# A change to a kernel

A Trainium2 kernel in Tile. Each change is traced through the code before it is run; then its result is given, and at the end why.

## The inputs

From the reference program:

~~~python
D_MODEL = 1024
BATCH = 1
SEQ = 256
DEPTH = 2
CHUNK = 64
Q_BLOCK = 128
MEM_LEN = 256
GMLP_BLOCK = 128
A_GROUPS = 4
A_CH = 128
A_WIDTH = A_GROUPS * A_CH
B_HEADS = 4
B_HEAD_DIM = 128
B_WIDTH = B_HEADS * B_HEAD_DIM
C_HEADS = 4
C_QK_DIM = 64
C_V_DIM = 2 * C_QK_DIM
C_WIDTH = C_HEADS * C_V_DIM
D_GROUPS = 8
D_WIDTH = 512
CONV_W = 3
EVEN_IN = 2 * A_WIDTH + 3 * B_WIDTH + B_HEADS
ODD_IN = 2 * (2 * C_HEADS * C_QK_DIM) + C_WIDTH + 3 * D_WIDTH
EVEN_MIX = A_WIDTH + B_WIDTH
ODD_MIX = C_WIDTH + D_WIDTH
M_HEADS = 4
M_HEAD_DIM = D_MODEL // M_HEADS
D_FF = 2816
N_EXPERTS = 8
TOP_K = 2
D_FF_EXPERT = 3584
REL_BUCKETS = 32
REL_MAX_DIST = 128
EPS = 1e-6
N_EVEN = (DEPTH + 1) // 2
N_ODD = DEPTH // 2
kernel_name = 'hybrid_streaming_encoder_gmlp_fox_diffattn_shortconv_moe'
~~~

The reference program's inputs, by name, type and shape:

~~~text
x: float32 [1, 256, 1024]
mem: float32 [1, 256, 1024]
norm_mix: float32 [2, 1024]
norm_mem_q: float32 [2, 1024]
norm_mem_kv: float32 [2, 1024]
norm_ffn: float32 [2, 1024]
norm_final: float32 [1024]
even_w_in: float32 [1, 1024, 2564]
fox_b_f: float32 [1, 4]
gmlp_v_gain: float32 [1, 512]
gmlp_w_s: float32 [1, 4, 128, 128]
gmlp_b_s: float32 [1, 4, 128]
even_w_out: float32 [1, 1024, 1024]
odd_w_in: float32 [1, 1024, 3072]
diff_lambda_q1: float32 [1, 64]
diff_lambda_k1: float32 [1, 64]
diff_lambda_q2: float32 [1, 64]
diff_lambda_k2: float32 [1, 64]
diff_subln_gain: float32 [1, 512]
conv_w: float32 [1, 3, 512]
odd_w_out: float32 [1, 1024, 1024]
rel_bias: float32 [32, 4]
mem_w_q: float32 [2, 1024, 1024]
mem_w_kv: float32 [2, 1024, 2048]
mem_w_o: float32 [2, 1024, 1024]
ffn_w_gate: float32 [1, 1024, 2816]
ffn_w_up: float32 [1, 1024, 2816]
ffn_w_down: float32 [1, 2816, 1024]
router_w: float32 [1, 1024, 8]
moe_w_gate: float32 [1, 8, 1024, 3584]
moe_w_up: float32 [1, 8, 1024, 3584]
moe_w_down: float32 [1, 8, 3584, 1024]
~~~

## The kernel

This version passes the check below. Parts that the changes do not touch are left out, as marked.

~~~python
import math
from contextlib import ExitStack
import numpy as np
import concourse.bass as bass
import concourse.tile as tile
from concourse import mybir
from concourse.masks import make_identity
from concourse._compat import with_exitstack
F32 = mybir.dt.float32
F32R = mybir.dt.float32r
I32 = mybir.dt.int32
AF = mybir.ActivationFunctionType
OP = mybir.AluOpType
AX = mybir.AxisListType
PSUM = bass.MemoryType.PSUM
DRAM = bass.MemoryType.DRAM
P = 128
D = 1024
KT = D // P
S = 256
EPS = 1e-6
NEG = -1.0e30
H = 4
# ... lines 24 to 32 stand in the diff
LAM_INIT = 0.8 - 0.6 * math.exp(-0.3)
GELU_C = 2.0 * math.sqrt(2.0 / math.pi)
def rel_onehot():
    m = np.zeros((32, 512), np.float32)
    for i in range(512):
        rel = i - 255
        n = abs(rel)
        if n < 8:
            b = n
        else:
            b = 7 + sum(n >= t for t in (8, 12, 16, 23, 32, 46, 64, 91))
# ... lines 44 to 46 left out
def trunk_kernel(ctx: ExitStack, tc: tile.TileContext, io, out, stop=None):
    nc = tc.nc
    cp = ctx.enter_context(tc.tile_pool(name="const", bufs=1))
    xp = ctx.enter_context(tc.tile_pool(name="resid", bufs=1))
    rawp = ctx.enter_context(tc.tile_pool(name="raw", bufs=2))
    wp = ctx.enter_context(tc.tile_pool(name="wsplit", bufs=3))
    catp = ctx.enter_context(tc.tile_pool(name="cat", bufs=1))
    dp = ctx.enter_context(tc.tile_pool(name="dram", bufs=1, space=DRAM))
    psum = ctx.enter_context(ExitStack())
    mmp = psum.enter_context(tc.tile_pool(name="mm", bufs=2, space=PSUM))
    trp = psum.enter_context(tc.tile_pool(name="tr", bufs=2, space=PSUM))
    accp = psum.enter_context(tc.tile_pool(name="acc", bufs=4, space=PSUM))
    x = [xp.tile([P, D], F32, tag=f"x{t}", name=f"x{t}") for t in range(2)]
    ident = cp.tile([P, P], F32, tag="ident", name="ident")
    make_identity(nc, ident)
# ... lines 62 to 65 left out
    pools = {"raw": [(rawp, "raw")], "w": [wp], "split": WSPLIT}
    cnt = {"raw": 0, "w": 0}
    gate = []
    chain = {}
    def behind(*names):
        st = ExitStack()
        for nm in names:
            st.enter_context(tc.issue_after(chain[nm].ins))
        return st
    def pick(kind):
        lst = pools[kind]
        p = lst[cnt[kind] % len(lst)]
        cnt[kind] += 1
        return p
    def load_raw(src, a, b, parts=1):
        p, tag = pick("raw")
        r = p.tile([P, a, b], F32, tag=tag, name="raw")
        m = a // parts
        for i in range(parts):
            with behind(*gate):
                chain["dma"] = nc.sync.dma_start(r[:, i * m:(i + 1) * m, :], src[:, i * m:(i + 1) * m, :])
            gate.clear()
        return r
    def load_w(src, a, b, parts=1):
        r = load_raw(src, a, b, parts)
        p = pick("w")
        wh = p.tile([P, a, b], F32R, tag="wh", name="wh")
        wl = p.tile([P, a, b], F32R, tag="wl", name="wl")
        rf, hf, lf = (v.rearrange("p a b -> p (a b)") for v in (r, wh, wl))
        n = a * b // parts
        for part in range(parts):
            for i, c0, c1 in pools["split"]:
                sl = slice(part * n + c0 * n // 8, part * n + c1 * n // 8)
                if i == 0:
                    chain["wh"] = nc.scalar.activation(hf[:, sl], rf[:, sl], AF.Copy)
                elif i == 1:
                    chain["wl"] = nc.vector.tensor_sub(lf[:, sl], rf[:, sl], hf[:, sl].bitcast(F32))
                else:
                    nc.gpsimd.tensor_sub(lf[:, sl], rf[:, sl], hf[:, sl].bitcast(F32))
        return wh, wl
    def split_to(hi, lo, src):
        return (nc.scalar.activation(hi, src, AF.Copy),
                nc.vector.tensor_sub(lo, src, hi.bitcast(F32)))
    def mm3(jobs, w_left, first, last, bank=False):
        with ExitStack() as st:
            for i, (ps, ah, al, bh, bl) in enumerate(jobs):
                f = first and (i == 0 if bank else all(j[0] is not ps for j in jobs[:i]))
                mm = nc.tensor.matmul(ps, ah, bh, start=f, stop=False, skip_group_check=bank)
                if bank and i == 0:
                    st.enter_context(tc.issue_after(mm.ins))
                nc.tensor.matmul(ps, *((ah, bl) if w_left else (al, bh)), start=False, stop=False, skip_group_check=bank)
            for i, (ps, ah, al, bh, bl) in enumerate(jobs):
                e = last and all(j[0] is not ps for j in jobs[i + 1:])
                mm = nc.tensor.matmul(ps, *((al, bh) if w_left else (ah, bl)), start=False, stop=e, skip_group_check=bank)
        return mm
    def rstd_of(ss, n, w=1, out=None, eps=EPS):
        ms = sm.tile([P, w], F32, tag="ms", name="ms")
        nc.vector.tensor_scalar(ms, ss, 1.0 / n, eps, op0=OP.mult, op1=OP.add)
        rs = sm.tile([P, w], F32, tag="rs", name="rs") if out is None else out
        chain["Pool"] = nc.gpsimd.tensor_tensor(rs, ms, mhalf[:, :w], op=OP.pow)
        return rs
    def norm_rows(xt, g, dst):
        ss = sm.tile([P, 2], F32, tag="ss", name="ss")
        lo, hi = slice(0, D // 2), slice(D // 2, D)
        nc.scalar.activation(dst[:, lo], xt[:, lo], AF.Square, accum_out=ss[:, 0:1])
        nc.vector.tensor_scalar(ss[:, 0:1], ss[:, 0:1], 1.0 / D, EPS, op0=OP.mult, op1=OP.add)
        nc.scalar.activation(dst[:, hi], xt[:, hi], AF.Square, accum_out=ss[:, 1:2])
        rs = rstd_of(ss[:, 1:2], D, eps=ss[:, 0:1])
        for i, sl in enumerate((lo, hi)):
            chain["norm"] = nc.vector.scalar_tensor_tensor(dst[:, sl], xt[:, sl], rs, g[i] if type(g) is list else g[:, sl], op0=OP.mult, op1=OP.mult)
        return ss
    def out_proj(cat, w, order, hook=None):
        ch, cl = cat
        acc = [[accp.tile([P, 512], F32, tag="acc", name="acc") for _ in range(2)] for _ in range(2)]
        def step(i, t, w2):
            wh, wl = w2
            for n in range(2):
                mm3([(acc[t][n], ch[:, order[i] * 2 + k, t * P:(t + 1) * P], cl[:, order[i] * 2 + k, t * P:(t + 1) * P],
                      wh[:, k, n * 512:(n + 1) * 512], wl[:, k, n * 512:(n + 1) * 512])
                     for k in range(2)], False, i == 0, i == 3)
        def piece(i):
            return load_w(w[order[i] * 256:(order[i] + 1) * 256, :].rearrange("(k p) n -> p k n", p=P), 2, D)
        for i in range(2):
            w2 = piece(i)
            for t in range(2):
                step(i, t, w2)
        last = [piece(2), piece(3)]
        for t in range(2):
            for i in range(2):
                step(2 + i, t, last[i])
            if hook is not None:
                hook(t, acc)
        return acc
    def add_resid(acc, tiles=(0, 1)):
        for t in tiles:
            for n in range(2):
                sl = x[t][:, n * 512:(n + 1) * 512]
                chain["resid"] = nc.vector.tensor_tensor(sl, sl, acc[t][n], op=OP.add)
# ... lines 164 to 172 left out
    def route_consts():
# ... lines 174 to 179 left out
        nc.tensor.transpose(gcp, gcr, ident[0:KT, 0:KT])
# ... lines 181 to 194 left out
        iota2 = cp.tile([P, 2, SCAP], F32, tag="iota2", name="iota2")
        nc.gpsimd.iota(iota2, pattern=[[0, 2], [1, SCAP]], base=0, channel_multiplier=0,
# ... lines 197 to 201 left out
    pA = ctx.enter_context(tc.tile_pool(name="acts", bufs=1))
    ps2 = ctx.enter_context(tc.tile_pool(name="xs", bufs=2))
    with ExitStack() as pre:
        sm = pre.enter_context(tc.tile_pool(name="small", bufs=4))
        ec = pre.enter_context(tc.tile_pool(name="preconst", bufs=1))
        s4 = pre.enter_context(tc.tile_pool(name="s4", bufs=6))
        s6 = pre.enter_context(tc.tile_pool(name="s6", bufs=3))
        def bank(shape, name="mm"):
            return trp.tile(shape, F32, tag="tr", name=name)
        def t4(shape, name, dt=F32):
            return s4.tile(shape, dt, tag="s4", name=name)
        def load_gain(vec):
            g = pA.tile([P, D], F32, tag="gain", name="gain")
            nc.sync.dma_start(g, bcast(vec, 0, [[1, D]]))
            return g
        def transpose_into(xs, t, dh, dl, wide=False):
            for gidx in range(2):
                if t and wide:
                    ps = accp.tile([P, 4, P], F32, tag="acc", name="tps")
                else:
                    ps = bank([P, 4, P], "tps")
                for k in range(4):
                    kk = gidx * 4 + k
                    nc.tensor.transpose(ps[:, k, :], xs[:, kk * P:(kk + 1) * P], ident)
                sl = (slice(None), slice(gidx * 4, gidx * 4 + 4), slice(t * P, (t + 1) * P))
                split_to(dh[sl], dl[sl], ps)
        def xnorm_T(vec, src, kind, g0=None, wide=False):
            g = load_gain(vec) if g0 is None else g0
            dh = pA.tile([P, KT, S], F32R, tag=kind + "h", name=kind + "h")
            dl = pA.tile([P, KT, S], F32R, tag=kind + "l", name=kind + "l")
            for t in range(2):
                xs = ps2.tile([P, D], F32, tag="xs", name="xs")
                if kind == "m":
                    nc.sync.dma_start(xs, src[0, t * P:(t + 1) * P, :])
                    xt = xs
                    junk = s4.tile([P, D], F32, tag="s4", name="junk")
                    ss = sm.tile([P, 1], F32, tag="ss", name="ss")
                    nc.scalar.activation(junk, xt, AF.Square, accum_out=ss)
                    rs = rstd_of(ss, D)
                    nc.vector.scalar_tensor_tensor(xs, xt, rs, g, op0=OP.mult, op1=OP.mult)
# ... lines 242 to 246 left out
        def proj_ws(act, w, ncols, c0, into=None):
            ah, al = act
            wh, wl = load_w(w[:, c0:c0 + 256].rearrange("(k p) n -> p k n", p=P), KT, 256)
            ps = mmp.tile([P, 2, S], F32, tag="mm", name="pws") if into is None else into
            for f in range(2):
                o = ps[:, f, :]
                mm3([(o, wh[:, k, f * P:(f + 1) * P], wl[:, k, f * P:(f + 1) * P], ah[:, k, :], al[:, k, :])
                     for k in range(KT)], True, True, True)
            return ps
        def proj_ts(act, w, c0):
            ah, al = act
            pss = [accp.tile([P, 512], F32, tag="acc", name="pts") for _ in range(2)]
            for half in range(2):
                wh, wl = load_w(w[half * 512:(half + 1) * 512, c0:c0 + 512].rearrange("(k p) n -> p k n", p=P), 4, 512)
                for t in range(2):
                    mm3([(pss[t], ah[:, half * 4 + k, t * P:(t + 1) * P], al[:, half * 4 + k, t * P:(t + 1) * P],
                          wh[:, k, :], wl[:, k, :]) for k in range(4)], False, half == 0, half == 1)
            return pss
        def gelu(dst, src):
            n = dst.shape[-1]
            z = t4([P, n], "gz")
            nc.scalar.activation(z, src, AF.Copy, scale=0.5)
# ... lines 269 to 275 left out
        def mem_norm(l):
            mem_kv["T"] = xnorm_T(io["norm_mem_kv"][l], io["mem"], "m", wide=l == 0)
            mem_kv["K"] = pA.tile([P, KT, S], F32, tag="K", name="K")
            mem_kv["V"] = []
        def mem_k_piece(l, i):
            ps = proj_ws(mem_kv["T"], io["mem_w_kv"][l], 256, i * 256)
            nc.scalar.activation(mem_kv["K"][:, 2 * i:2 * i + 2, :], ps, AF.Copy)
        def mem_v_half(l, i):
            pss = proj_ts(mem_kv["T"], io["mem_w_kv"][l], D + i * 512)
            if i == 0:
                v = pA.tile([P, 2, 2, 512], F32R, tag="V", name="V")
                v = [v[:, j, :, :] for j in range(2)]
            else:
                v = [s6.tile([P, 2, 512], F32R, tag="s6", name="V") for _ in range(2)]
            mem_kv["V"].append(v)
            for t in range(2):
                split_to(v[0][:, t, :], v[1][:, t, :], pss[t])
        def mem_attend(l, xT, filler):
            K, V = mem_kv["K"], mem_kv["V"]
            def query(h):
                ps = proj_ws(xT, io["mem_w_q"][l], 256, h * 256)
                q = t4([P, 2, 2, S], "mq", F32R)
                nc.scalar.activation(q[:, 0, :, :], ps, AF.Copy, scale=1.0 / 16.0)
# ... lines 299 to 301 left out
                split_to(k[:, 0, :, :], k[:, 1, :, :], K[:, 2 * h:2 * h + 2, :])
                return q, k
            def probs(h, q, k, pr):
                lg = bank([P, 2, S], "mlg")
                ts = [slice(t * P, (t + 1) * P) for t in range(2)]
                mm3([(lg[:, t, :], q[:, 0, c, ts[t]], q[:, 1, c, ts[t]], k[:, 0, c, :], k[:, 1, c, :])
# ... lines 308 to 317 left out
            pr2 = [t4([P, 2, 2, S], "mpr") for _ in range(2)]
# ... lines 319 to 324 left out
            def transposed(h):
                tp = bank([P, 2, S], "mtp")
                for kt in range(2):
                    for t in range(2):
                        nc.tensor.transpose(tp[:, kt, t * P:(t + 1) * P], prob[h][:, t, kt * P:(kt + 1) * P], ident)
# ... lines 330 to 339 left out
                o = mmp.tile([P, 2, S], F32, tag="mm", name="mo")
# ... lines 341 to 353 left out
        row = pA.tile([1, D], F32, tag="gain", name="row")
# ... lines 355 to 357 left out
        first = [accp.tile([P, 512], F32, tag="acc", name="gp") for _ in range(2)]
# ... lines 359 to 382 left out
        def probs_T(L, h, name):
            tp = bank([P, 3, P], name)
# ... lines 385 to 389 left out
        def even_mixer(xT):
# ... lines 391 to 416 left out
            cps = accp.tile([P, 2, 4], F32, tag="acc", name="cps")
# ... lines 418 to 451 left out
            for h in range(H):
# ... lines 453 to 455 left out
                o = mmp.tile([P, S], F32, tag="mm", name="eo")
                hs = slice(h * P, (h + 1) * P)
# ... lines 458 to 469 left out
            for t in range(2):
# ... lines 471 to 475 left out
                rs = rstd_of(ss, 128, H)
# ... lines 477 to 496 left out
        def ffn(xT):
            xh, xl = xT
            hh, hl = cat_tiles()
            acc = [[accp.tile([P, 512], F32, tag="acc", name="acc") for _ in range(2)] for _ in range(2)]
            nch = DFF // 256
            def gate_up(c):
                gp = proj_ws(xT, io["ffn_w_gate"][0], 256, c * 256)
                up = proj_ws(xT, io["ffn_w_up"][0], 256, c * 256, bank([P, 2, S], "pwu"))
                sg = t4([P, 2, S], "fsg")
# ... lines 506 to 509 left out
            def down(c):
                wh, wl = load_w(io["ffn_w_down"][0][c * 256:(c + 1) * 256, :].rearrange("(k p) n -> p k n", p=P), 2, D)
                j = (c % 4) * 2
                for t in range(2):
                    mm3([(acc[t][n], hh[:, j + k, t * P:(t + 1) * P], hl[:, j + k, t * P:(t + 1) * P],
                          wh[:, k, n * 512:(n + 1) * 512], wl[:, k, n * 512:(n + 1) * 512])
                         for n in range(2) for k in range(2)], False, c == 0, c == nch - 1)
# ... lines 517 to 565 left out
        def odd_mixer(xT, bias):
# ... lines 567 to 569 left out
            for i in range(2):
                ps = proj_ws(xT, w, 256, i * 256)
                nc.scalar.activation(qT[:, 2 * i:2 * i + 2, :], ps, AF.Copy, scale=0.125)
            for i in range(2):
                ps = proj_ws(xT, w, 256, 512 + i * 256)
                nc.scalar.activation(kT[:, 2 * i:2 * i + 2, :], ps, AF.Copy)
            L = [s6.tile([P, H, 384], F32, tag="s6", name=f"oL{s}") for s in range(2)]
            sums = [None, None]
            for s in range(2):
# ... lines 579 to 586 left out
                mx = sm.tile([P, H, 2], F32, tag="omx", name="omx", bufs=2)
                sums[s] = sm.tile([P, H, 2], F32, tag="osum", name="osum", bufs=2)
# ... lines 589 to 604 left out
            for t in range(2):
                nc.scalar.activation(v[:, t, :], pss[t], AF.Copy)
            cat = cat_tiles()
            ov = [accp.tile([P, H, P], F32, tag="acc", name="oo") for _ in range(2)]
            pts = [probs_T(L[0], 0, "opt")]
            for h in range(H):
                if h + 1 < H:
                    pts.append(probs_T(L[0], h + 1, "opt"))
                pt = pts[h]
                hs = slice(h * P, (h + 1) * P)
                nc.tensor.matmul(ov[0][:, h, :], pt[:, 0, :], v[:, 0, hs], start=True, stop=True)
                nc.tensor.matmul(ov[1][:, h, :], pt[:, 1, :], v[:, 0, hs], start=True, stop=False)
                nc.tensor.matmul(ov[1][:, h, :], pt[:, 2, :], v[:, 1, hs], start=False, stop=True)
            for t in range(2):
# ... lines 619 to 622 left out
                rs = rstd_of(ss, 128, H)
                nc.vector.tensor_scalar(rs, rs, 1.0 - LAM_INIT, None, op0=OP.mult)
                for h in range(H):
                    nc.vector.scalar_tensor_tensor(o[:, h, :], ov[t][:, h, :], rs[:, h:h + 1],
                                                   gSub[:, h * P:(h + 1) * P], op0=OP.mult, op1=OP.mult)
                tp = bank([P, H, P], "ont")
                for h in range(H):
                    nc.tensor.transpose(tp[:, h, :], o[:, h, :], ident)
                split_to(cat[0][:, 0:4, t * P:(t + 1) * P], cat[1][:, 0:4, t * P:(t + 1) * P], tp)
            for i in range(2):
                hT = t4([P, 2, S], "chT")
                ps = proj_ws(xT, w, 256, 1536 + i * 256)
                nc.scalar.activation(hT, ps, AF.Copy)
                ps = proj_ws(xT, w, 256, 2560 + i * 256)
                y = t4([P, 2, S], "cy")
                nc.vector.tensor_tensor(y, hT, ps, op=OP.mult)
                c = hT
# ... lines 640 to 648 left out
                split_to(cat[0][:, 4 + 2 * i:6 + 2 * i, :], cat[1][:, 4 + 2 * i:6 + 2 * i, :], c)
# ... lines 650 to 682 left out
    with ExitStack() as moe:
        mA = moe.enter_context(tc.tile_pool(name="macts", bufs=1))
        sm = moe.enter_context(tc.tile_pool(name="msmall", bufs=2))
        m2 = moe.enter_context(tc.tile_pool(name="macts2", bufs=2))
        raw2 = moe.enter_context(tc.tile_pool(name="raw2", bufs=RAW2))
        def mbank(shape, name="mm"):
            return trp.tile(shape, F32, tag="tr", name=name)
        xl = mA.tile([P, 2, D], F32R, tag="xl", name="xl")
        comb = mA.tile([P, 2, NE + 1], F32, tag="comb", name="comb")
        msk = mA.tile([P, 2, NE], F32, tag="msk", name="msk")
        pos = mA.tile([P, 2, NE], F32, tag="pos", name="pos")
        lgs = mA.tile([P, 2, NE], F32, tag="lgs", name="lgs")
        rank = mA.tile([P, 2, NE], F32, tag="rank", name="rank")
        byp = mA.tile([P, 4, NE], F32, tag="byp", name="byp")
        pm = mA.tile([P, NE, NE], F32, tag="pm", name="pm")
        cint = mA.tile([1, NE + 1], I32, tag="cint", name="cint")
        ids = [0] + [None] * (NE - 1)
        rht = pA.tile([P, 2, KT, P], F32, tag="V", name="rht")
        hN = [ps2.tile([P, D], F32, tag="xs", name=f"h{t}") for t in range(2)]
        g = pA.tile([P, D], F32, tag="gain", name="g")
        nc.gpsimd.dma_start(g, bcast(io["norm_ffn"][1], 0, [[1, D]]))
        se_first = m2.tile([P, 2, P], F32, tag="sg", name="se", bufs=1)
        first_gather = []
        def route(t, acc):
            add_resid(acc, (t,))
            ht = rht[:, t, :, :]
            for gidx in range(2):
                tp = mbank([P, 4, P], "rtp")
                for k in range(4):
                    kk = gidx * 4 + k
                    nc.tensor.transpose(tp[:, k, :], x[t][:, kk * P:(kk + 1) * P], ident)
                chain["ht"] = nc.scalar.activation(ht[:, gidx * 4:gidx * 4 + 4, :], tp, AF.Copy)
            lp = mmp.tile([P, NE], F32, tag="mm", name="rlp")
            for kk in range(KT):
                chain["lp"] = nc.tensor.matmul(lp, ht[:, kk, :], wr[:, kk, :], start=kk == 0, stop=kk == KT - 1)
# ... lines 718 to 721 left out
            junk = mA.tile([P, 512], F32, tag="y", name="junk")
            with behind("ht"):
                for n in range(2):
                    chain["ACT"] = nc.scalar.activation(junk, x[t][:, n * 512:(n + 1) * 512], AF.Square,
                                                        accum_out=ss[:, n:n + 1])
            nc.vector.tensor_tensor(ss[:, 0:1], ss[:, 0:1], ss[:, 1:2], op=OP.add)
            rstd_of(ss[:, 0:1], D, out=comb[:, t, NE:NE + 1])
            c1 = sm.tile([P, NE, NE], F32, tag="c1", name="c1", bufs=1)
            c2 = sm.tile([P, NE, NE], F32, tag="c2", name="c2", bufs=1)
# ... lines 731 to 740 left out
            def gather(t, i):
                for k in range(4):
                    kk = i * 4 + k
                    nc.tensor.matmul(first_gather[i][:, k, :], hN[t][:, kk * P:(kk + 1) * P], se_first[:, t, :],
                                     start=t == 0 and k == 0, stop=t == 1, skip_group_check=True)
            if t:
                first_gather.extend(accp.tile([P, 4, P], F32, tag="acc", name="xg") for _ in range(2))
                with behind("lp"):
                    gather(0, 0)
            pp = mmp.tile([P, NE], F32, tag="mm", name="pp")
            if t:
                nc.tensor.matmul(pp, ones, msk[:, 0, :], start=True, stop=False)
            chain["pp"] = nc.tensor.matmul(pp, ustr, msk[:, t, :], start=t == 0, stop=True)
# ... lines 754 to 762 left out
        def places():
            cc = mbank([P, NE], "cc")
# ... lines 765 to 769 left out
            c1 = sm.tile([P, NE, NE], F32, tag="c1", name="c1", bufs=1)
# ... lines 771 to 776 left out
            for i, src in enumerate((pos[:, 0, :], pos[:, 1, :], iota[:, 0:NE], cc)):
                c2 = sm.tile([P, NE, NE], F32, tag="c2", name="c2", bufs=1)
# ... lines 779 to 782 left out
            nc.vector.tensor_scalar(over[:, 1:2], byp[:, 3, SMALL[-1]:SMALL[-1] + 1], float(CAP - SCAP), None, op0=OP.add)
# ... lines 784 to 786 left out
            for p in range(1, NE):
                ids[p] = nc.values_load(cint[0:1, p:p + 1], engines=[mybir.EngineType.SP], min_val=0, max_val=NE - 1,
                                        skip_runtime_bounds_check_because="an expert's number lies in 0..7")
        def gates():
            for t in range(2):
# ... lines 792 to 803 left out
                nc.scalar.activation(ge[:, 1:2], ge[:, 0:1], AF.Exp, scale=comb[:, t, NE:NE + 1])
# ... lines 805 to 809 left out
                c2 = sm.tile([P, NE, NE], F32, tag="c2", name="c2", bufs=1)
                nc.vector.tensor_tensor(c2, pm, s0[:, None, :].to_broadcast([P, NE, NE]), op=OP.mult)
                nc.vector.tensor_reduce(comb[:, t, 0:NE], c2, axis=AX.X, op=OP.add)
        def slots(dst, t, e):
            at = byp[:, t, e:e + 1] if ids[1] is not None else pos[:, t, e:e + 1]
            chain["DVE"] = nc.vector.tensor_scalar(dst, iota2 if e in SMALL else iota, at, None, op0=OP.is_equal)
        def gained(kk, e, n, src):
            dh, dl = (xg_all[i][:, 0:n, kk, :] for i in range(2))
            g1 = gc[:, kk:kk + 1]
            chain["ACT"] = nc.scalar.activation(dh, src, AF.Copy, scale=g1)
            for i in range(n):
                if e + i in SMALL:
                    dst = hi = dh[:, i, SCAP:P]
                    rows = src[:, i, SCAP:P]
                else:
                    dst, hi, rows = dl[:, i, :], dh[:, i, :], src[:, i, :]
                chain["DVE"] = nc.vector.scalar_tensor_tensor(dst, rows, g1, hi.bitcast(F32), op0=OP.mult, op1=OP.subtract)
        def xg_of(i):
            return [a[:, i, :, :] for a in xg_all]
        def gather_pair(e):
            n = min(2, NE - e)
            se = m2.tile([P, 2, 2, P], F32R, tag="sg", name="sp", bufs=1)
# ... lines 832 to 834 left out
            for q in range(4):
                if q < 2:
                    ps = mbank([P, 2, 2, P], "xg")
                else:
                    ps = accp.tile([P, 2, 2, P], F32, tag="acc", name="xg")
                for k in range(2):
                    kk = 2 * q + k
                    sl = slice(kk * P, (kk + 1) * P)
                    for t in range(2):
                        nc.tensor.matmul(ps[:, k, :, :], xh[t][:, sl], se[:, t, :, :], start=t == 0, stop=False)
# ... lines 845 to 851 stand in the diff
                slots(se[:, t, :], t, e)
            return se
        def slot_rstd(e):
            se = one_hot(e)
            tp = mbank([P, 1], "rsp")
            for t in range(2):
                nc.tensor.matmul(tp, se[:, t, :], comb[:, t, NE:NE + 1], start=t == 0, stop=t == 1)
            rs = m2.tile([P, 1], F32, tag="rs", name="rs")
            nc.vector.tensor_copy(rs, tp)
            return rs
        def slots_T(e):
            se = one_hot(e)
            tp = mbank([P, 2, P], "setp")
            for t in range(2):
                nc.tensor.transpose(tp[:, t, :], se[:, t, :], ident)
# ... lines 867 to 875 stand in the diff
                    f = first and which == 0 and all(j[0] is not ps for j in jobs[:i])
                    e = last and which == 1 and all(j[0] is not ps for j in jobs[i + 1:])
                    mm = nc.tensor.matmul(ps, a, b[which], start=f, stop=e)
            return mm
        def gate_up(e, c, xg, ready=(), between=None):
            xgh, xgl = xg
            res = []
            ready = list(ready)
            for w in (wg, wu):
# ... lines 885 to 943 stand in the diff
            return y
        def scatter(e, st, y, n):
            sl = slice(n * 512, (n + 1) * 512)
            for t in range(2):
                ps = mbank([P, 512], "sc")
                for i in range(2):
                    nc.tensor.matmul(ps, st[:, t, :], y[:, i, :], start=i == 0, stop=i == 1)
                nc.vector.scalar_tensor_tensor(x[t][:, sl], ps, comb[:, t, e:e + 1], x[t][:, sl],
                                               op0=OP.mult, op1=OP.add)
        acc = out_proj(cat, io["mem_w_o"][1], (0, 1, 2, 3), hook=route if stop is None else None)
        if stop is not None:
            add_resid(acc)
        if done(4):
            return
        pools["raw"] = ([(rawp, "raw")] + [(pA, tag) for tag in ("mh", "ml", "nh", "nl", "K")]
                        + [(raw2, "raw")] * RAW2 + [(pA, "V"), (rawp, "raw")])
        cnt["raw"] = cnt["w"] = 0
        pools["split"] = WSPLIT_MOE
        xg_all = [catp.tile([P, 2, KT, P], F32R, tag=tg, name=tg) for tg in ("ch", "cl")]
        xg = xg_of(1)
        w_first = [gate_piece(wg, 0, 0, 0)]
        with behind("ACT", "DVE", "Pool"):
# ... lines 966 to 972 stand in the diff
                hi, lo = (a[:, 1, i * 4:i * 4 + 4, :] for a in xg_all)
                chain["ACT"] = nc.scalar.activation(hi, first_gather[i], AF.Copy)
                chain["DVE"] = nc.vector.tensor_sub(lo, first_gather[i], hi.bitcast(F32))
        xh = [ps2.tile([P, D], F32R, tag="xs", name=f"xh{t}") for t in range(2)]
        def final_gain():
            p, tag = pick("raw")
            row = p.tile([1, D], F32, tag=tag, name="gfrow")
            nc.sync.dma_start(row, io["norm_final"].rearrange("(a n) -> a n", a=1))
            p, tag = pick("raw")
            gf = p.tile([P, D], F32, tag=tag, name="gf")
            for n in range(2):
                ps = accp.tile([P, 512], F32, tag="acc", name="gfp")
                nc.tensor.matmul(ps, ones[0:1, :], row[:, n * 512:(n + 1) * 512], start=True, stop=True)
                nc.scalar.activation(gf[:, n * 512:(n + 1) * 512], ps, AF.Copy)
            return gf
        twice = mA.tile([P, SCAP], F32, tag="twice", name="twice")
        for i in range(2):
            nc.gpsimd.tensor_copy(twice[i * SCAP:(i + 1) * SCAP, :], ident[i * SCAP:(i + 1) * SCAP, i * SCAP:(i + 1) * SCAP])
        prev = y = st = nrs = pyacc = gf = None
        for e in range(NE):
            for c in range(nch):
                if e == NE - 1 and c == nch - 1:
                    gf = final_gain()
                def between():
                    nonlocal y, st, nrs
# ... lines 998 to 1004 stand in the diff
                if e == 0 and c == 0:
                    with behind("ACT", "DVE"):
                        gu = gate_up(e, c, xg, w_first)
                        rs = slot_rstd(0)
                else:
                    gu = gate_up(e, c, xg, between=between)
                if e == 0 and c in (1, 2):
                    with behind("wh", "wl"):
                        if c == 1:
                            places()
                            gates()
                        else:
                            for t in range(2):
                                split_to(xh[t], xl[:, t, :], x[t])
# ... lines 1019 to 1029 stand in the diff
                        pyacc = nacc
# ... lines 1031 to 1037 stand in the diff
            yo = [pA.tile([P, 2, D], F32, tag=("ml", "V")[t], name="yo") for t in range(2)]
            ss = [sm.tile([P, 2], F32, tag="ss", name="ss") for _ in range(2)]
            lo, hi = slice(0, 512), slice(512, D)
            before(0)
            for t in range(2):
                nc.scalar.activation(yo[t][:, 1, lo], x[t][:, lo], AF.Square, accum_out=ss[t][:, 0:1])
                nc.gpsimd.tensor_tensor(yo[t][:, 0, lo], x[t][:, lo], gf[:, lo], op=OP.mult)
                nc.vector.tensor_scalar(ss[t][:, 0:1], ss[t][:, 0:1], 1.0 / D, EPS, op0=OP.mult, op1=OP.add)
            before(1)
            rs = []
            for t in range(2):
                nc.scalar.activation(yo[t][:, 1, hi], x[t][:, hi], AF.Square, accum_out=ss[t][:, 1:2])
                rs.append(rstd_of(ss[t][:, 1:2], D, eps=ss[t][:, 0:1]))
            for t in range(2):
# ... lines 1052 to 1061 stand in the diff
        cv = nc.values_load(cint[0:1, NE:NE + 1], min_val=0, max_val=S + CAP - SCAP,
                            skip_runtime_bounds_check_because="a count of 256 tokens lies in 0..256")
        with tc.If(cv > CAP):
            for e in range(NE):
                for r0 in range(SCAP if e in SMALL else CAP, S, P):
                    se = mA.tile([P, 2, P], F32, tag="y", name="se_o")
                    ws = min(P, S - r0)
                    if ws < P:
                        nc.vector.memset(se, 0.0)
                    po = sm.tile([P, 2], F32, tag="po", name="po")
                    nc.vector.tensor_scalar(po, byp[:, 0:2, e], float(-r0), None, op0=OP.add)
                    for t in range(2):
                        nc.vector.tensor_scalar(se[:, t, 0:ws], iota[:, 0:ws], po[:, t:t + 1], None, op0=OP.is_equal)
                    sr = m2.tile([P, 2, P], F32, tag="sg", name="sr_o", bufs=1)
# ... lines 1076 to 1078 left out
                    for gidx in range(2):
                        ps = mbank([P, 4, P], "xg_ps")
                        for k in range(4):
                            kk = gidx * 4 + k
                            for t in range(2):
                                for i, xx in enumerate((xh[t], xl[:, t, :])):
                                    nc.tensor.matmul(ps[:, k, :], xx[:, kk * P:(kk + 1) * P].bitcast(F32), sr[:, t, :],
                                                     start=t == i == 0, stop=t == i == 1)
                            nc.vector.tensor_scalar(xgo[:, kk, :], ps[:, k, :], gc[:, kk:kk + 1], None, op0=OP.mult)
                    tp = mbank([P, 3, P], "st_ps")
                    for t in range(2):
                        nc.tensor.transpose(tp[:, t, :], se[:, t, :], ident)
                    for t in range(2):
                        nc.tensor.matmul(tp[:, 2, 0:1], se[:, t, :], comb[:, t, e:e + 1], start=t == 0, stop=t == 1)
                    st = m2.tile([P, 2, P], F32, tag="st", name="st_o", bufs=1)
                    nc.vector.tensor_copy(st, tp[:, 0:2, :])
# ... lines 1095 to 1101 stand in the diff
                            raws = [load_raw(w[ids[e], half * 512:(half + 1) * 512, c * 512:(c + 1) * 512]
                                             .rearrange("(k p) n -> p k n", p=P), 4, 512) for half in range(2)]
                            for f in range(4):
                                for kk in range(KT):
                                    nc.tensor.matmul(ps[:, f, :], raws[kk // 4][:, kk % 4, f * P:(f + 1) * P],
                                                     xgo[:, kk, :], start=kk == 0, stop=kk == KT - 1)
                            sgs.append(ps)
                        ho = m2.tile([P, 4, P], F32, tag="sg", name="ho", bufs=1)
                        nc.scalar.activation(ho, sgs[0], AF.Silu)
                        nc.vector.tensor_tensor(ho, ho, sgs[1], op=OP.mult)
                        for half in range(2):
                            rr = c * 512 + half * 256
                            rw = load_raw(wd[ids[e], rr:rr + 256, :].rearrange("(k p) n -> p k n", p=P), 2, D)
                            for k in range(2):
# ... lines 1116 to 1122 stand in the diff
                        nc.vector.tensor_scalar(y[:, sl], yo[n], gs, None, op0=OP.mult)
                    for t in range(2):
                        for n in range(2):
                            sl = slice(n * 512, (n + 1) * 512)
# ... lines 1127 to 1132 stand in the diff
        "diff_lambda_q2", "diff_lambda_k2", "diff_subln_gain", "conv_w", "odd_w_out", "rel_bias", "mem_w_q",
        "mem_w_kv", "mem_w_o", "ffn_w_gate", "ffn_w_up", "ffn_w_down", "router_w", "moe_w_gate", "moe_w_up",
        "moe_w_down"]
def kernel(**inputs):
    import concourse.bacc as _bacc
    from concourse.bass_utils import run_bass_kernel_spmd as _run
    nc = _bacc.Bacc("TRN2", target_bir_lowering=False, num_devices=1)
    arrays, io = {}, {}
    for name in _INS:
        a = np.ascontiguousarray(inputs[name])
        arrays[f"in_{name}_dram"] = a
        io[name] = nc.dram_tensor(f"in_{name}_dram", a.shape, mybir.dt.from_np(a.dtype), kind="ExternalInput").ap()
    oh = rel_onehot()
    arrays["in_onehot_dram"] = oh
    io["onehot"] = nc.dram_tensor("in_onehot_dram", oh.shape, F32, kind="ExternalInput").ap()
    out = nc.dram_tensor("out_0_dram", (1, S, D), F32, kind="ExternalOutput").ap()
# ... lines 1149 to 1152 left out
~~~

## The check

Each version is built for the chip and then run in the instruction-level simulator with its race detector on. The run must end, and the outputs must be finite and agree with the reference within bounds. A version can fail by a data race, a semaphore race, a deadlock, NaN or inf, wrong values, a read of memory that it has not written, or a refusal by the build. The simulator fills memory that was never written with NaN and refuses most reads of bytes that still belong to an earlier tile. Tile gives a tile its slot at its first write; tiles of one tag take their slots in the order in which the code first writes them, while other ready work may be reordered; a deadlock over slots is found when the kernel is built.

## Change 1, to the kernel above

~~~diff
--- before.py
+++ after.py
@@ -24,9 +24,10 @@
 DFF = 2816
 DFFE = 3584
 NE = 8
-RAW2 = 4
+RAW2 = 3
 WSPLIT = ((0, 0, 4), (1, 0, 4), (0, 4, 8), (1, 4, 8))
 WSPLIT_MOE = ((0, 0, 4), (0, 4, 8), (1, 0, 8))
+CHUNKS = ((0, 1024), (1024, 1024), (2048, 1024), (3072, 512))
 CAP = 128
 SCAP = 64
 SMALL = (2, 4, 7)
@@ -845,7 +846,7 @@
                         nc.tensor.matmul(ps[:, k, :, :], xl[:, t, sl], se[:, t, :, :], start=False, stop=t == 1)
                     gained(kk, e, n, ps[:, k, 0:n, :])
         wg, wu, wd = io["moe_w_gate"][0], io["moe_w_up"][0], io["moe_w_down"][0]
-        nch = DFFE // 512
+        nch = len(CHUNKS)
         def one_hot(e):
             se = m2.tile([P, 2, P], F32, tag="sg", name="so", bufs=1)
             for t in range(2):
@@ -867,9 +868,10 @@
             st = m2.tile([P, 2, P], F32R, tag="st", name="st", bufs=1)
             nc.scalar.activation(st, tp, AF.Copy)
             return st
-        def gate_piece(w, e, c, half):
-            return load_w(w[ids[e], half * 512:(half + 1) * 512, c * 512:(c + 1) * 512]
-                          .rearrange("(k p) n -> p k n", p=P), 4, 512)
+        def gate_piece(w, e, c, i):
+            c0, n = CHUNKS[c]
+            k = 2048 // n
+            return load_w(w[ids[e], i * k * P:(i + 1) * k * P, c0:c0 + n].rearrange("(k p) n -> p k n", p=P), k, n)
         def mm2(jobs, first, last):
             for which in range(2):
                 for i, (ps, a, *b) in enumerate(jobs):
@@ -885,59 +887,69 @@
                 if res and between is not None:
                     with behind("PE"):
                         between()
-                ps = accp.tile([P, 512], F32, tag="acc", name="gu")
-                for half in range(2):
-                    wh, wl = ready.pop(0) if ready else gate_piece(w, e, c, half)
+                n = CHUNKS[c][1]
+                k, last = 2048 // n, n // 256 - 1
+                ps = [accp.tile([P, 512], F32, tag="acc", name="gu") for _ in range(n // 512)]
+                for i in range(last + 1):
+                    wh, wl = ready.pop(0) if ready else gate_piece(w, e, c, i)
+                    jobs = [(ps[m], xgh[:, i * k + j, :], xgl[:, i * k + j, :], wh[:, j, m * 512:(m + 1) * 512],
+                             wl[:, j, m * 512:(m + 1) * 512]) for m in range(len(ps)) for j in range(k)]
                     if e in SMALL:
-                        mm = mm2([(ps, xgh[:, half * 4 + k, :], wh[:, k, :], wl[:, k, :]) for k in range(4)],
-                                 half == 0, half == 1)
+                        mm = mm2([(p, a, u, v) for p, a, _, u, v in jobs], i == 0, i == last)
                     else:
-                        mm = mm3([(ps, xgh[:, half * 4 + k, :], xgl[:, half * 4 + k, :], wh[:, k, :], wl[:, k, :])
-                                  for k in range(4)], False, half == 0, half == 1)
+                        mm = mm3(jobs, False, i == 0, i == last)
                 res.append(ps)
                 chain["PE"] = mm
             return res
         def gated(e, res, rs):
+            m = len(res[0])
             if e in SMALL:
-                sg = m2.tile([P, 2, 512], F32, tag="sgs", name="sgs", bufs=1)
-                for i in range(2):
-                    nc.scalar.activation(sg[:, i, :], res[i], AF.Copy, scale=rs)
+                sg = m2.tile([P, 2, m, 512], F32, tag="sg", name="sgs", bufs=1)
+                for j in range(m):
+                    for i in range(2):
+                        nc.scalar.activation(sg[:, i, j, :], res[i][j], AF.Copy, scale=rs)
                 return sg
-            sg = m2.tile([P, 512], F32, tag="sg", name="sg", bufs=1)
-            nc.scalar.activation(sg, res[0], AF.Silu, scale=rs)
-            nc.vector.scalar_tensor_tensor(sg, res[1], rs, sg, op0=OP.mult, op1=OP.mult)
+            sg = m2.tile([P, m, 512], F32, tag="sg", name="sg", bufs=1)
+            for j in range(m):
+                nc.scalar.activation(sg[:, j, :], res[0][j], AF.Silu, scale=rs)
+                nc.vector.scalar_tensor_tensor(sg[:, j, :], res[1][j], rs, sg[:, j, :], op0=OP.mult, op1=OP.mult)
             return sg
-        def down_w(e, c, parts=1):
-            return [load_w(wd[ids[e], c * 512 + half * 256:c * 512 + half * 256 + 256, :]
-                           .rearrange("(k p) n -> p k n", p=P), 2, D, parts) for half in range(2)]
-        def to_hT(e, sg, pool=pA, tag="gain"):
-            if e in SMALL:
-                tp = mbank([P, 2, 4, SCAP], "htp")
-                for i in range(2):
-                    for k in range(4):
-                        nc.tensor.matmul(tp[:, i, k, :], sg[:, i, k * P:(k + 1) * P], twice, start=True, stop=True)
-                h = m2.tile([P, 4, SCAP], F32, tag="hsm", name="hsm", bufs=1)
-                nc.scalar.activation(h, tp[:, 0, :, :], AF.Silu)
-                nc.vector.tensor_tensor(h, h, tp[:, 1, :, :], op=OP.mult)
-                hs = pool.tile([P, 4, P], F32R, tag=tag, name="hs")
-                chain["hh"], chain["hl"] = split_to(hs[:, :, 0:SCAP], hs[:, :, SCAP:P], h)
-                return hs, None
-            tp = mbank([P, 4, P], "htp")
-            for k in range(4):
-                nc.tensor.transpose(tp[:, k, :], sg[:, k * P:(k + 1) * P], ident)
-            hs = pool.tile([P, 2, 4, P], F32R, tag=tag, name="hs")
-            hh, hl = hs[:, 0, :, :], hs[:, 1, :, :]
-            chain["hh"], chain["hl"] = split_to(hh, hl, tp)
-            return hh, hl
-        def down(c, hT, yacc, w2, ns=(0, 1)):
-            hh, hl = hT
+        def down_piece(e, c, i, parts=1):
+            f0 = CHUNKS[c][0] + i * 256
+            return load_w(wd[ids[e], f0:f0 + 256, :].rearrange("(k p) n -> p k n", p=P), 2, D, parts)
+        def to_hT(e, sg, homes):
+            hT = []
+            for j, (pool, tag) in zip(range(sg.shape[-2]), homes):
+                hs = pool.tile([P, 2, 4, P], F32R, tag=tag, name="hs")
+                if e in SMALL:
+                    tp = mbank([P, 2, 4, SCAP], "htp")
+                    for i in range(2):
+                        for k in range(4):
+                            nc.tensor.matmul(tp[:, i, k, :], sg[:, i, j, k * P:(k + 1) * P], twice, start=True, stop=True)
+                    h = m2.tile([P, 4, SCAP], F32, tag="hsm", name="hsm", bufs=1)
+                    nc.scalar.activation(h, tp[:, 0, :, :], AF.Silu)
+                    nc.vector.tensor_tensor(h, h, tp[:, 1, :, :], op=OP.mult)
+                    hh = hs[:, 0, :, :]
+                    chain["hh"], chain["hl"] = split_to(hh[:, :, 0:SCAP], hh[:, :, SCAP:P], h)
+                    hT.append((hh, None))
+                    continue
+                tp = mbank([P, 4, P], "htp")
+                for k in range(4):
+                    nc.tensor.transpose(tp[:, k, :], sg[:, j, k * P:(k + 1) * P], ident)
+                hh, hl = hs[:, 0, :, :], hs[:, 1, :, :]
+                chain["hh"], chain["hl"] = split_to(hh, hl, tp)
+                hT.append((hh, hl))
+            return hT
+        def down(c, hT, yacc, i, w2):
+            hh, hl = hT[i // 2]
+            wh, wl = w2
+            first, last = c == i == 0, c == nch - 1 and i == CHUNKS[c][1] // 256 - 1
+            kn = [(i % 2 * 2 + k, k, n) for n in range(2) for k in range(2)]
             if hl is None:
-                return mm2([(yacc[n], hh[:, half * 2 + k, :], w2[half][0][:, k, n * 512:(n + 1) * 512],
-                             w2[half][1][:, k, n * 512:(n + 1) * 512])
-                            for half in range(2) for n in ns for k in range(2)], c == 0, c == nch - 1)
-            return mm3([(yacc[n], hh[:, half * 2 + k, :], hl[:, half * 2 + k, :],
-                  w2[half][0][:, k, n * 512:(n + 1) * 512], w2[half][1][:, k, n * 512:(n + 1) * 512])
-                 for half in range(2) for n in ns for k in range(2)], False, c == 0, c == nch - 1)
+                return mm2([(yacc[n], hh[:, kk, :], wh[:, k, n * 512:(n + 1) * 512], wl[:, k, n * 512:(n + 1) * 512])
+                            for kk, k, n in kn], first, last)
+            return mm3([(yacc[n], hh[:, kk, :], hl[:, kk, :], wh[:, k, n * 512:(n + 1) * 512],
+                         wl[:, k, n * 512:(n + 1) * 512]) for kk, k, n in kn], False, first, last)
         def split_y(yacc, n, pool=mA, tag="y"):
             y = pool.tile([P, 2, 512], F32R, tag=tag, name="y")
             split_to(y[:, 0, :], y[:, 1, :], yacc[n])
@@ -966,7 +978,7 @@
             w_first.append(gate_piece(wg, 0, 0, 1))
         pools["split"] = ((0, 0, 4), (0, 4, 8), (2, 0, 2), (2, 2, 4), (2, 4, 6), (2, 6, 8))
         with behind("wh"):
-            w_first.append(gate_piece(wu, 0, 0, 0))
+            w_first.append(gate_piece(wg, 0, 0, 2))
         pools["split"] = WSPLIT_MOE
         with behind("wh", "wl"):
             for i in range(2):
@@ -998,7 +1010,7 @@
                     if c == 1 and e:
                         scatter(e - 1, st, y, 0)
                         y = split_y(pyacc, 1)
-                    elif c == 4:
+                    elif c == 2:
                         st = slots_T(e)
                     elif c == nch - 1 and e + 1 < NE:
                         nrs = slot_rstd(e + 1)
@@ -1019,11 +1031,12 @@
                 if c == nch - 1 and e % 2 == 0 and e + 1 < NE:
                     gather_pair(e + 1)
                 if prev is not None:
-                    w2 = down_w(*prev[:2])
+                    w2 = [down_piece(*prev[:2], i) for i in range(2)]
                 sg = gated(e, gu, rs)
                 if prev is not None:
                     pe, pc, phT, nacc = prev
-                    down(pc, phT, nacc, w2)
+                    for i in range(CHUNKS[pc][1] // 256):
+                        down(pc, phT, nacc, i, w2[i] if i < 2 else down_piece(pe, pc, i))
                     if c == 1 and e:
                         scatter(e - 1, st, y, 1)
                     if pc == nch - 1:
@@ -1031,7 +1044,7 @@
                         y = split_y(pyacc, 0)
                 if c == 0:
                     yacc = [mmp.tile([P, 512], F32, tag="mm", name=f"y{n}") for n in range(2)]
-                hT = to_hT(e, sg) if e + 1 < NE or c + 1 < nch else to_hT(e, sg, mA, "y")
+                hT = to_hT(e, sg, ((mA, "hs"), (pA, "gain")))
                 prev = (e, c, hT, yacc)
             xg, rs = xg_of(e % 2), nrs
         def finish(gf, before):
@@ -1052,10 +1065,11 @@
                 nc.scalar.activation(yo[t][:, 0, lo], yo[t][:, 0, lo], AF.Copy, scale=rs[t])
                 nc.vector.scalar_tensor_tensor(yo[t][:, 0, hi], x[t][:, hi], rs[t], gf[:, hi], op0=OP.mult, op1=OP.mult)
                 nc.sync.dma_start(out[0, t * P:(t + 1) * P, :], yo[t][:, 0, :])
-        pe, pc, (hh, hl), yacc = prev
+        pe, pc, hT, yacc = prev
         with behind("hh", "hl"):
-            w2 = down_w(pe, pc, 2)
-        down(pc, (hh, hl), yacc, w2)
+            w2 = [down_piece(pe, pc, i, 2) for i in range(2)]
+        for i in range(2):
+            down(pc, hT, yacc, i, w2[i])
         def last_scatter(n):
             scatter(pe, st, split_y(yacc, n, pA, ("gain", "nh")[n]), n)
         finish(gf, last_scatter)
@@ -1095,7 +1109,7 @@
                     gs = m2.tile([P, 1], F32, tag="rs", name="gs_o")
                     nc.vector.tensor_copy(gs, tp[:, 2, 0:1])
                     yo = [mmp.tile([P, 512], F32, tag="mm", name=f"yo{n}") for n in range(2)]
-                    for c in range(nch):
+                    for c in range(DFFE // 512):
                         sgs = []
                         for w in (wg, wu):
                             ps = accp.tile([P, 4, P], F32, tag="acc", name="gu_o")
@@ -1116,7 +1130,7 @@
                                 kk = half * 2 + k
                                 for n in range(2):
                                     nc.tensor.matmul(yo[n], ho[:, kk, :], rw[:, k, n * 512:(n + 1) * 512],
-                                                     start=c == 0 and kk == 0, stop=c == nch - 1 and kk == 3)
+                                                     start=c == 0 and kk == 0, stop=c == DFFE // 512 - 1 and kk == 3)
                     y = catp.tile([P, D], F32, tag="cl", name="y_o")
                     for n in range(2):
                         sl = slice(n * 512, (n + 1) * 512)
@@ -1127,6 +1141,7 @@
                             ps = mbank([P, 512], "sc_o")
                             nc.tensor.matmul(ps, st[:, t, :], y[:, sl], start=True, stop=True)
                             nc.vector.tensor_tensor(x[t][:, sl], x[t][:, sl], ps, op=OP.add)
+            cnt["raw"] = 3
             finish(final_gain(), lambda n: None)
 _INS = ["x", "mem", "norm_mix", "norm_mem_q", "norm_mem_kv", "norm_ffn", "norm_final", "even_w_in", "fox_b_f",
         "gmlp_v_gain", "gmlp_w_s", "gmlp_b_s", "even_w_out", "odd_w_in", "diff_lambda_q1", "diff_lambda_k1",
~~~

### Trace

1. The hunks in order.
- Constants: `RAW2` goes from 4 to 3, and `CHUNKS` gives three chunks of 1024 columns and one of 512.
- `nch` becomes 4.
- `gate_piece` has shape [P,k,n] with k = 2048//n.
- `gate_up` takes 1 or 2 "acc" banks per weight and 4 or 2 pieces.
- `gated` puts `sgs` under tag "sg" and adds an m axis.
- `down_piece`, `to_hT` and `down`: hT becomes a list with homes (mA,"hs") and (pA,"gain"), and down runs per 256-row piece.
- `w_first[2]` becomes the third gate piece.
- `between`: `slots_T` moves from c == 4 to c == 2.
- The main loop and the tail use the new helpers.
- The overflow branch uses `DFFE // 512`, and `cnt["raw"] = 3` precedes its final gain.

2. Coverage of the chunks. The starts are 0, 1024, 2048 and 3072, with sizes 1024, 1024, 1024 and 512, which sum to 3584 = DFFE. For n = 1024, k = 2 and `last` = 3, so pieces i = 0..3 take rows i*256 to i*256+256, up to 1024. For n = 512, k = 4 and `last` = 1, giving rows 0..511 and 512..1023. The matching xg index `i * k + j` ends at 3*2+1 = 7, and at 1*4+3 = 7. Each raw tile stays 2048 fp32 = 8 KiB. The split bounds use n = 2048 in flat order and cover the tile.

3. Do the start flags clear a bank twice? Jobs run m outer, j inner. At i == 0, `all(j[0] is not ps ...)` holds for the first job of ps[0] and the first of ps[1], which are separate banks. Stop is set at i == last on the last job of each. A matmul writes m*512 to m*512+512, one 2 KiB bank. `mm2` receives (p, a, u, v), and `*b` unpacks to the two weights. The flags are sound.

4. Can "acc" (4 slots) run short? For c = 0..2, wg takes 2 and wu takes 2, so 4 are live until `gated`. `between` runs with at most 2 live and uses only mbank, for scatter, `slots_T` and `slot_rstd`. `gather_pair` draws two "acc" tiles before `gated`, but only at c == nch-1 = 3, where gate_up holds one bank per weight: 2+2 = 4. `final_gain` draws before gate_up(7,3), after gated(7,2) has read its banks. `first_gather` holds 2 and is read by the split before gate_up(0,0). No cycle appears here.

5. `w_first` is now wg pieces 0, 1 and 2. `ready.pop(0)` in the wg loop pops them for i = 0,1,2 and loads i = 3; `ready` is then empty for wu. The "wsplit" pool has 3 slots per tag, all taken by w_first. Piece 3 waits for the matmuls of piece 0, which come earlier in the code and depend on the xg split, also earlier. That split sits behind "wh" and "wl" of finished pieces, so the chain ends.

6. Tag "sg", one slot. Users are se_first, so, sp, sg/sgs, and sr_o/ho. Is sgs alive while another is written? From `gated` to `to_hT` come only down, scatter (tag "tr" PSUM) and split_y (tag "y"). The one_hot calls in `between` and in gather_pair precede `gated` of the same trip. The sgs size is 2*2*512*4 = 8 KiB.

7. Space. sg grows from 2 to 8 KiB, the sgs tag of 4 KiB disappears, hs adds 4 KiB, and raw2 gives back 8 KiB. The net is -2 KiB. "gain" holds 4 KiB in either use.

8. hT lifetime. At trip c, down(prev) is written before to_hT(c), and "hs" and "gain" have one slot each. For c = 3 `sg.shape[-2]` is 1, so only "hs" is taken. Down with i = 0..3 reads hT[0],hT[0],hT[1],hT[1], with kk = i%2*2+k; f0 = start+i*256 names the same features as sg[:, j, k*P...]. At i = 3, k = 1 the feature block is 7: j = 1, kk = 3. `first` is true only at c = 0, i = 0, and `last` at c = 3, i = 1. For the small experts hh's halves 0:64 and 64:128 are both written by split_to, and hs[:,1] is never read because hl is None.

9. Down weights. Two pieces are loaded before `gated`; pieces 2 and 3 load inline after pieces 0 and 1 are consumed. At most three wh slots are needed. For prev c = 3, only two pieces are used.

10. Moving `slots_T` to c == 2. For e > 0, scatter(e-1, st, y, 1) runs in trip c = 1 after down, so the single "st" slot is free before c = 2. For e = 0, `places()` and `gates()` run at the end of gate_up(0,1), so `ids[1]` is set and byp written before `between` at c = 2. xh is written after gate_up(0,2) and first read by gather_pair(1) at c = 3. The order holds.

11. yacc with 2 "mm" slots. y0 of the new expert is first written by down in trip c = 1. pyacc[0] is read by split_y in trip 0, and pyacc[1] in `between` of c = 1. Both reads come before.

12. The raw ring, where a wrong count would hang. Entries are 0 rawp, 1 mh, 2 ml, 3 nh, 4 nl, 5 K, 6-8 raw2, 9 V, 10 rawp, so there are 11. Per expert there are 28 gate and 14 down picks. Before final_gain at (7,3): gates 7*28+24 = 220, downs 7*14+8 = 106, in all 326, and 326 mod 11 = 7. The row takes entry 7 and gf entry 8, both raw2. Next, gate (7,3) takes 9,10,0,1; down (7,2) takes 2,3,4,5; the last two pieces take 6 and 7. raw2 then holds gf and two pieces in 3 slots; the older raw2 tile and the row are already consumed. gf stays out of "ml" and "V" (yo) and of "gain" and "nh" (split_y). All those tags have finished readers earlier in the code.

13. The tail. prev is (7, 3, hT, yacc) with hT in "hs"; down i = 0,1 uses hT[0] and sets stop at i = 1. split_y(…,"gain") follows down(7,2), the last reader of the old gain tile.

14. Overflow branch. It keeps 512-column chunks with `DFFE // 512` = 7 trips in both start and stop tests. Loads there: 8+3 = 11 blocks, 7*6 each = 462, from count 338 to 800, and 800 mod 11 = 8, which would put gf in "V". `cnt["raw"] = 3` puts the row in nh and gf in nl, apart from yo's "ml" and "V", and before() does nothing there. Readers of the earlier nh and nl raws come first.

15. Operand legality. Matmul operands remain F32R pairs or F32 pairs from SBUF into PSUM. gated reads at most one PSUM tensor per Vector instruction: res[1][j] with sg in SBUF. GpSimd gains no PSUM operand. Cross-engine orders come from tile tracking of unchanged kinds of access.

16. Weighing. No fault was found. The riskiest new accesses are gf's place in the shrunken ring, closed by 326 mod 11 = 7, and the four live "acc" banks, closed by the 512-wide chunk at c == nch-1. Left-out lines of the helpers could only matter through `places`/`gates`, whose call order is printed. The forecast is a pass.

Verdict before the run: it passes the check (chance of passing: 88 in 100).

### Result

The version passed the check. It also gave the right result on a Trainium2 chip.

## Why change 1 passed

A near version deadlocked:

~~~text
DeadlockException: Deadlock detected!
Tile yo_21276 (needed by I-21283, InstTensorTensor from kernel.py::1057) is waiting for a slot of tag 'V' of pool 'acts' (bufs=1); all of that tag's slots are held by gf_21268.
If the tiles on a line above must be live at the same time, raise bufs= for their tag or give some of them another tag.
  line 1163, in kernel: with tile.TileContext(nc) as tc:
~~~

From that version to this one:

~~~diff
--- before.py
+++ after.py
@@ -1142,4 +1142,5 @@
                             nc.tensor.matmul(ps, st[:, t, :], y[:, sl], start=True, stop=True)
                             nc.vector.tensor_tensor(x[t][:, sl], x[t][:, sl], ps, op=OP.add)
+            cnt["raw"] = 3
             finish(final_gain(), lambda n: None)
 _INS = ["x", "mem", "norm_mix", "norm_mem_q", "norm_mem_kv", "norm_ffn", "norm_final", "even_w_in", "fox_b_f",
~~~

The place most easily broken is the second `final_gain()` in the overflow branch. Its `gf` comes from the 11-entry raw ring.

Before the branch the count is 8*42 + 2 = 338. The branch runs 11 blocks (two each for the three `SMALL` experts, one each for the other five) with 7*6 = 42 picks each, 462 in all, giving 800. 800 mod 11 = 8, so without a reset `row` takes entry 8 (raw2) and `gf` takes entry 9, `(pA, "V")`.

`finish` then writes `yo[1]`, whose home is `("ml", "V")[t]`, with `nc.gpsimd.tensor_tensor(yo[t][:, 0, lo], x[t][:, lo], gf[:, lo], op=OP.mult)`. That instruction reads `gf`, so the one "V" slot cannot be released before the write that needs it. The near version's message names exactly this: the tile `yo_21276`, needed by an `InstTensorTensor`, waits for a slot of tag 'V', which `gf_21268` holds.

`cnt["raw"] = 3` puts `row` in "nh" and `gf` in "nl", which `finish` does not use there. In the main path 326 mod 11 = 7 puts `row` and `gf` in raw2. The deciding rule, one slot per live tile of a `bufs=1` tag, is in the message; the counts come from the code.

The trace in hindsight. Step 14 decided it, reaching 800 mod 11 = 8 and "V"; steps 12 and 14 recount correctly. Step 6 is false in "come only down, scatter (tag "tr" PSUM) and split_y": `down_piece` loads and the "mm" `yacc` tiles stand there too, none using "sg". Its "one_hot calls in `between` and in gather_pair" is also wrong: `gather_pair` makes its own `se`, and `slot_rstd(0)` is omitted. Step 14's "in both start and stop tests" is wrong: the start test is `c == 0 and kk == 0`. Step 16's "could only matter through `places`/`gates`" is a guess, since part of `gather_pair` is left out as well. The pass settles the slot and space doubts of steps 4 to 7 and 12.

To carry over. When a change alters how many tiles a rotating list of borrowed tags hands out, recount the index at every later long-lived pick, rarely taken branches included, and compare its tag with the tags written while that tile is still read.
